# A change to a kernel

A Trainium2 kernel in Tile. Each change is traced through the code before it is run; then its result is given, and at the end why.

## The inputs

From the reference program:

~~~python
D_MODEL = 1024
BATCH = 1
SEQ = 256
DEPTH = 2
D_PLE = 256
SB_HEADS = 8
SB_HEAD_DIM = 64
SB_WIDTH = SB_HEADS * SB_HEAD_DIM
MLA_HEADS = 4
MLA_NOPE_DIM = 128
MLA_ROPE_DIM = 64
MLA_QK_DIM = MLA_NOPE_DIM + MLA_ROPE_DIM
MLA_V_DIM = 128
MLA_WIDTH = MLA_HEADS * MLA_V_DIM
Q_LORA = 256
KV_LORA = 128
D_MIX = SB_WIDTH + MLA_WIDTH
IN_COLS = 3 * SB_WIDTH + Q_LORA + KV_LORA + MLA_ROPE_DIM
D_FF = 2816
ROPE_THETA = 10000.0
EPS = 1e-6
Q_BLOCK = 128
kernel_name = "hybrid_stickbreak_mla_macaron_ple"
_drawn_inputs = setup_inputs
def setup_inputs(seed: int = 0) -> dict:
    key = jax.random.key(seed)
    ks = iter(jax.random.split(key, 32))
    def w(shape, fan_in):
        return jax.random.normal(next(ks), shape, jnp.float32) * (fan_in ** -0.5)
    def gain(shape):
        return 1.0 + 0.02 * jax.random.normal(next(ks), shape, jnp.float32)
    L = DEPTH
    return {
        "x": jax.random.normal(next(ks), (BATCH, SEQ, D_MODEL), jnp.float32),
        "p": jax.random.normal(next(ks), (DEPTH, BATCH, SEQ, D_PLE), jnp.float32),
        "ffn1_norm": gain((L, D_MODEL)),
        "ffn1_w_gate": w((L, D_MODEL, D_FF), D_MODEL),
        "ffn1_w_up": w((L, D_MODEL, D_FF), D_MODEL),
        "ffn1_w_down": w((L, D_FF, D_MODEL), D_FF),
        "mix_norm": gain((L, D_MODEL)),
        "w_in": w((L, D_MODEL, IN_COLS), D_MODEL),
        "q_lat_norm": gain((L, Q_LORA)),
        "w_uq": w((L, Q_LORA, MLA_HEADS * MLA_QK_DIM), Q_LORA),
        "kv_lat_norm": gain((L, KV_LORA)),
        "w_ukv": w((L, KV_LORA, MLA_HEADS * (MLA_NOPE_DIM + MLA_V_DIM)), KV_LORA),
        "sb_out_norm": gain((L, SB_WIDTH)),
        "mla_out_norm": gain((L, MLA_WIDTH)),
        "w_out": w((L, D_MIX, D_MODEL), D_MIX),
        "ffn2_norm": gain((L, D_MODEL)),
        "ffn2_w_gate": w((L, D_MODEL, D_FF), D_MODEL),
        "ffn2_w_up": w((L, D_MODEL, D_FF), D_MODEL),
        "ffn2_w_down": w((L, D_FF, D_MODEL), D_FF),
        "ple_norm": gain((L, D_MODEL)),
        "w_ple_gate": w((L, D_MODEL, D_MODEL), D_MODEL),
        "w_ple_proj": w((L, D_PLE, D_MODEL), D_PLE),
        "final_norm": gain((D_MODEL,)),
    }
def setup_inputs(seed=0):
    import zlib
    import numpy as np
    out = dict(_drawn_inputs(seed))
    spreads = {}
    factors = {'ffn1_norm': 4.897,
     'q_lat_norm': 6.059,
     'kv_lat_norm': 3.285,
     'sb_out_norm': 18.246,
     'mla_out_norm': 18.037,
     'ffn2_norm': 7.793,
     'ple_norm': 64.0,
     'final_norm': 7.952}
    for name, (base, spread) in spreads.items():
        noise = np.random.default_rng([zlib.crc32(name.encode()), seed]).standard_normal(out[name].shape)
        drawn = base * np.exp(spread * noise) if base else spread * noise
        out[name] = __import__('jax').numpy.asarray(drawn.astype(out[name].dtype))
    for name, factor in factors.items():
        out[name] = (out[name] * factor).astype(out[name].dtype)
    return out
~~~

## The kernel

This version passes the check below. Parts that the changes do not touch are left out, as marked.

~~~python
import itertools
import math
from contextlib import ExitStack
import concourse.bass as bass
import concourse.tile as tile
from concourse import mybir
from concourse._compat import with_exitstack
F32 = mybir.dt.float32
F32R = mybir.dt.float32r
BF16 = mybir.dt.bfloat16
AF = mybir.ActivationFunctionType
ALU = mybir.AluOpType
AX = mybir.AxisListType
PSUM = bass.MemoryType.PSUM
P = 128
T = 256
DM = 1024
KC = DM // P
DFF = 2816
NBLK = -(-DFF // 512)
DEPTH = 2
EPS = 1e-6
BIG = 2.0**126
UNIT = 2048
PIECE = 1024
WARM = 11
SEVEN = (1, 2)
F_TAGS = ("sbq", "sbk", "v", "vm", "n0h", "n0l", "n1h", "n1l", "f4h", "f4l", "f5h", "f5l")
G_FFN1, G_MIX, G_Q, G_KV, G_SB, G_MLA, G_FFN2, G_PLE = 0, 8, 16, 18, 19, 23, 27, 35
G_LAYER = 43
C_ID, C_MSB, C_MMLA, C_TRI, C_NEG, C_FOLD = range(0, 6 * 128, 128)
C_COS, C_SIN, C_KCS = range(6 * 128, 12 * 128, 256)
C_ALL = 12 * 128
@with_exitstack
def trunk(ctx: ExitStack, tc: tile.TileContext, xT, xr, pT, w, gains, fgain, consts, out):
    nc = tc.nc
    pool = lambda name, bufs=1, **k: ctx.enter_context(tc.tile_pool(name=name, bufs=bufs, **k))
    cpool = pool("const")
    raw_p = pool("raw", 6)
    w_p = pool("w", 6)
    x_p = pool("x", 2)
    h_p = pool("h", 1)
    at_p = f_p = pool("att", 1)
    tp = pool("tmp", 2)
    ps = pool("ps", 8, space=PSUM)
    def bank(name):
        return ps.tile([P, 512], F32, tag="A", name=name)
    def pair(name):
        return bank(name).rearrange("p (a b) -> p a b", a=2)
    def bc(t, n):
        return t.unsqueeze(1).to_broadcast([P, n, T])
    table = [nc.scalar.preload_act_table_set("natural_log_exp_and_others")]
    g_sb = cpool.tile([P, DEPTH * G_LAYER + KC], F32, name="g_sb")
    nc.scalar.dma_start(g_sb, gains)
    h = h_p.tile([P, 2, DM], F32, tag="h", name="h")
    ones = cpool.tile([P, P], F32, name="ones")
    nc.gpsimd.memset(ones, 1.0)
    warm = bank("warm")
    for _ in range(WARM):
        nc.tensor.matmul(warm[:, :P], ones, ones, start=True, stop=True)
    c_sb = cpool.tile([P, C_ALL - 4 * P], F32, name="c_sb")
    c_r = cpool.tile([P, 5 * P], F32R, name="c_r")
    ident = c_sb[:, 0:P]
    fold, cosT, sinT, kcs = (c_sb[:, c - 4 * P : c - 4 * P + n] for c, n in ((C_FOLD, P), (C_COS, T), (C_SIN, T), (C_KCS, T)))
    id_r, msb_r, mmla_r, tri_r, neg_r = (c_r[:, i * P : (i + 1) * P] for i in range(5))
    def load_ident():
        after(nc.sync.dma_start(c_sb[:, 0:P], consts[:, C_ID : C_ID + P]), newest_load[0])
    def load_consts():
        c = tp.tile([P, 768], F32, tag="w2", name="c")[:, : 5 * P]
        after(nc.sync.dma_start(c, consts[:, 0 : 5 * P]), newest_load[0])
        after(nc.sync.dma_start(c_sb[:, P:], consts[:, C_FOLD:]), newest_load[0])
        nc.vector.tensor_copy(c_r, c)
    def after(later, earlier):
        tc.add_manual_dep(later.ins, earlier.ins.name, mybir.DependencyInfo(mybir.DependencyClass.NoSync, mybir.DependencyReason.DATA), reason="order")
    def logs_after(i):
        table[0] = nc.scalar.preload_act_table_set("natural_log_exp_and_others")
        after(table[0], i)
    at = [0]
# ... lines 79 to 81 left out
    class Unit:
        def __init__(self, nk, cols=None, sub=1, cut=1, again=None):
            self.u = at[0] if again is None else again.u
            at[0] += again is None
            self.cols = cols or UNIT // nk
            self.per = max(1, PIECE // self.cols)
            self.sub, self.cut = sub, cut
            self.parts, self.here = {}, set()
        def load(self, q, i):
            name = f"{self.u}_{q}_{i}_{next(ids)}"
            if q not in self.parts:
                self.parts[q] = tuple(w_p.tile([P, PIECE], F32R, tag=f"w{e}", name=f"w{e}{name}") for e in "hl")
            n = PIECE // self.sub
            wh, wl = (t[:, i * n : (i + 1) * n] for t in self.parts[q])
            r = raw_p.tile([P, PIECE], F32, tag="raw", name=f"raw{name}")[:, :n]
# ... lines 97 to 108 left out
        def ready(self):
            for k in range(UNIT // self.cols):
                self.at(k, 0, 0)
            return self
        def at(self, k, c0, c1):
            q, o = k // self.per, k % self.per * self.cols
            i = o * self.sub // PIECE
            if (q, i) not in self.here:
                self.here.add((q, i))
                self.load(q, i)
            return tuple(t[:, o + c0 : o + c1] for t in self.parts[q])
    class Seven:
        def __init__(self):
            self.u = at[0]
            at[0] += 2
            self.raw = {}
        def load(self, i):
            self.raw[i] = raw_p.tile([P, PIECE], F32, tag="raw", name=f"raw7_{self.u}_{i}")
            newest_load[0] = nc.sync.dma_start(self.raw[i], w[self.u + i // 2, :, i % 2 * PIECE : (i % 2 + 1) * PIECE])
        def sum(self, o, a, b, op=ALU.add):
            nc.vector.tensor_tensor(self.raw[o], self.raw[a], self.raw[b], op)
        def parts(self, i):
            r, name = self.raw[i], f"{self.u}_{i}_{next(ids)}"
            wh, wl = (w_p.tile([P, PIECE], F32R, tag=f"w{e}", name=f"w{e}7_{name}") for e in "hl")
            newest_wh[0] = nc.scalar.activation(wh, r, AF.Copy)
            nc.vector.tensor_tensor(wl, r, wh.bitcast(F32), ALU.subtract)
            return wh, wl
# ... lines 136 to 150 left out
    pe = [0.0]
    def soon(us, f):
        due.append((pe[0] + us, len(due), f))
    def tick(us):
        pe[0] += us
        while due and min(due)[0] <= pe[0]:
            i = min(due)
            due.remove(i)
            i[2]()
    def flush():
        while due:
            i = min(due)
            due.remove(i)
            i[2]()
    newest_mm = [None]
    def mm3(o, a, b, start, stop, **kw):
        (ah, al), (bh, bl) = a, b
        nc.tensor.matmul(o, ah, bh, start=start, stop=False, **kw)
        nc.tensor.matmul(o, ah, bl, start=False, stop=False, **kw)
        newest_mm[0] = nc.tensor.matmul(o, al, bh, start=False, stop=stop, **kw)
        tick(0.36 if o.shape[-1] <= T else 0.68)
    def both(x, *ix):
        return tuple(t[ix] for t in x)
    def tok(x, k, t):
        return both(x, slice(None), k, slice(t * P, (t + 1) * P))
    def pair_mm(o, u, x, between=None):
        for j in range(2):
            if j and between is not None:
                between()
            for k in range(KC):
                mm3(o[:, j], u.at(k, j * P, (j + 1) * P), both(x, slice(None), k), k == 0, k == KC - 1)
    def wide(us):
        return lambda k: us[k // 4].at(k % 4, 0, 512)
    def tok_mm(o, w_of, x, t, ks=range(KC)):
        for k in ks:
            mm3(o, tok(x, k, t), w_of(k), k == 0, k == KC - 1, skip_group_check=True)
    def wt(tag, name, n=2, width=T):
        return tp.tile([P, 768], F32, tag=tag, name=name)[:, : n * width].rearrange("p (a b) -> p a b", a=n)
    def flat(tag, name, dtype=F32):
        return tp.tile([P, 768 if dtype == F32 else 1536], dtype, tag=tag, name=name)[:, :512]
    def half(f):
        return slice(f * 512, (f + 1) * 512)
    def split(x, src, c, gcol, name, ts=slice(0, T)):
        xh, xl = x
        g = g_sb[:, gcol : gcol + 1]
        return (
            nc.scalar.activation(xh[:, c, ts], src, AF.Copy, scale=g),
            nc.vector.scalar_tensor_tensor(xl[:, c, ts], src, g, xh[:, c, ts].bitcast(F32), op0=ALU.mult, op1=ALU.subtract),
        )
    def new_x(name):
        return tuple(x_p.tile([P, KC, T], F32R, tag=f"x{s}", name=f"{name}{s}") for s in "hl")
    newest = [None, None]
    def rsqrt(v, shape, tag, name, **kw):
        y = tp.tile(shape, F32, tag=f"y{tag}", name=f"y_{name}", **kw)
        after(nc.scalar.activation(y, v, AF.Ln), table[0])
        newest[0] = nc.scalar.activation(y, y, AF.Exp, scale=-0.5)
        nc.vector.tensor_tensor(v, v, y, ALU.mult)
        nc.vector.scalar_tensor_tensor(v, v, -0.5, y, op0=ALU.mult, op1=ALU.mult)
        nc.vector.scalar_tensor_tensor(v, v, 1.5, y, op0=ALU.add, op1=ALU.mult)
        return v
    def mean(v, s, n):
        nc.vector.tensor_scalar(v, s, 1.0 / n, EPS, op0=ALU.mult, op1=ALU.add)
    class Norm:
        def __init__(self, name):
            self.name = name
            self.ss = tp.tile([P, 2, 3], F32, tag="hss", name=f"hss_{name}")
            self.parts = [0, 0]
            self.r = tp.tile([P, 2], F32, tag="hr", name=f"hr_{name}")
        def add(self, t, c):
            i = self.parts[t]
            self.parts[t] += 1
            junk = flat("w3", f"junk_{self.name}_{t}{i}", BF16)[:, : c.stop - c.start]
            return nc.scalar.activation(junk, h[:, t, c], AF.Square, accum_out=self.ss[:, t, i : i + 1])
        def done(self, t):
            v = self.r[:, t : t + 1]
            nc.vector.tensor_tensor(v, self.ss[:, t, 0:1], self.ss[:, t, 1:2], ALU.add)
            if self.parts[t] == 3:
                nc.vector.tensor_tensor(v, v, self.ss[:, t, 2:3], ALU.add)
            mean(v, v, DM)
            rsqrt(v, [P, 1], "r", f"{self.name}{t}")
        def col(self, t):
            return self.r[:, t : t + 1]
        def rows(self):
            d = wt("w1", f"dg_{self.name}")
            s = bank(f"rw_{self.name}")
            for t in range(2):
                nc.vector.tensor_scalar_mul(d[:, t, :P], ident, self.col(t))
                nc.tensor.matmul(s[:, t * P : (t + 1) * P], ones, d[:, t, :P], start=t == 0, stop=True, skip_group_check=True)
            v = tp.tile([P, T], F32, tag="rstd", name=f"r_{self.name}", bufs=1)
            nc.scalar.copy(v, s[:, :T])
            return v
    def turn_h(x, t, n, gcol, name):
        a = bank(f"xt{t}{n}_{name}")
        behind = newest_mm[0]
        for j in range(4):
            c = 4 * n + j
            after(nc.tensor.transpose(a[:, j * P : (j + 1) * P], h[:, t, c * P : (c + 1) * P], ident), behind)
        for j in range(4):
            c = 4 * n + j
            split(x, a[:, j * P : (j + 1) * P], c, gcol + c, name, slice(t * P, (t + 1) * P))
    def column(r, name):
        d = wt("w1", f"col_{name}")
        nc.vector.tensor_tensor(d[:, :, :P], r.rearrange("p (a b) -> p a b", a=2), ident.unsqueeze(1).to_broadcast([P, 2, P]), ALU.mult)
        c = tp.tile([P, 2], F32, tag="col", name=f"c_{name}")
        nc.vector.reduce_sum(c, d[:, :, :P], axis=AX.X)
        return c
    def down_mm(d, u, j, x, k, t, first, last):
        for n in range(2):
            mm3(d[t][n], tok(x, k, t), u.at(j, n * 512, (n + 1) * 512), first, last, skip_group_check=True)
    def four(name):
        return [[bank(f"{name}{t}{n}") for n in range(2)] for t in range(2)]
    def residual(x, n, d, t, scale, tag, gcol, wait=(1.2, 1.9)):
        for f in range(2):
            c = half(f)
            nc.vector.scalar_tensor_tensor(h[:, t, c], d[t][f], scale, h[:, t, c], op0=ALU.mult, op1=ALU.add)
            soon(wait[f], lambda f=f: turn_h(x, t, f, gcol, tag))
        for f in range(2):
            n.add(t, half(f))
        n.done(t)
    def lagging(chunks, d, x, scale, tag, gcol, lag, first=True):
        nx, nn = new_x(f"x_{tag}"), Norm(tag)
        N = len(chunks)
        for i in range(N + lag):
            for t, c in ((0, i), (1, i - lag)):
                if 0 <= c < N:
                    u, j, k = chunks[c]
                    down_mm(d, u, j, x(k), x.at(k), t, first and c == 0, c == N - 1)
                    if c == N - 1:
                        residual(nx, nn, d, t, scale, tag, gcol)
        return nx, nn
    class Of:
        def __init__(self, x):
            self.x = x
        def __call__(self, k):
            return self.x
        def at(self, k):
            return k
    class Gates:
        def __init__(self, tag):
            self.tag, self.f, self.s, self.turned = tag, {}, {}, {}
        def block(self, i):
            if i not in self.f:
                n = 4 if i < NBLK - 1 else 2
                self.f[i] = tuple(
                    f_p.tile([P, 4, T], F32R, tag=F_TAGS[2 * i + (q == "l")], name=f"f{q}_{self.tag}_{i}")[:, :n] for q in "hl"
                )
            return self.f[i]
        def __call__(self, k):
            return self.block(k // 4)
        def at(self, k):
            return k % 4
        def sums(self, i):
            a, b = self.turned[i, 0], self.turned[i, 1]
            lo, hi = slice(0, 2), slice(2, 4)
            e = SEVEN.index(i)
            out = tuple(f_p.tile([P, 4, T], F32R, tag=f"s{e}{q}", name=f"s{q}_{self.tag}_{i}") for q in "hl")
            two = [wt(f"w{2 + k}", f"sum{k}_{self.tag}_{i}") for k in range(2)]
            s1, s2, s3, s4 = (two[k // 2][:, k % 2].rearrange("p (a b) -> p a b", a=2) for k in range(4))
            nc.scalar.copy(s3, b[:, lo])
            nc.vector.tensor_tensor(s1, s3, b[:, hi], ALU.subtract)
            nc.vector.tensor_tensor(s2, s1, a[:, lo], ALU.subtract)
            nc.vector.tensor_tensor(s3, a[:, lo], s3, ALU.subtract)
            nc.vector.tensor_tensor(s4, s2, a[:, hi], ALU.add)
            for k in range(2):
                sh, sl = both(out, slice(None), slice(2 * k, 2 * k + 2))
                nc.scalar.activation(sh, two[k], AF.Copy)
                nc.vector.tensor_tensor(sl, two[k], sh.bitcast(F32), ALU.subtract)
            self.s[i] = out
        def seven(self, i):
            f, s = self.f[i], self.s[i]
            t0, t1 = slice(0, P), slice(P, T)
            def of(p, j):
                if p in (1, 2, 4):
                    return both(f, slice(None), j + 2 * (p != 1), t1 if p == 4 else t0)
                return both(s, slice(None), {5: 0, 6: 1, 7: 2, 3: 3}[p], slice(j * P, (j + 1) * P))
            return of
        def add(self, i, t, pr, more):
            f = self.block(i)
            n = 4 if i < NBLK - 1 else 2
            def go():
                a = bank(f"ft_{self.tag}_{i}{t}")[:, : n * P]
                behind = newest_mm[0]
                for j in range(n):
                    after(nc.tensor.transpose(a[:, j * P : (j + 1) * P], pr[:, j * P : (j + 1) * P], ident), behind)
                a = a.rearrange("p (a b) -> p a b", a=n)
                ks = slice(2 if i in SEVEN and t else 0, n)
                fh, fl = both(f, slice(None), ks, slice(t * P, (t + 1) * P))
                nc.scalar.activation(fh, a[:, ks], AF.Copy)
                nc.vector.tensor_tensor(fl, a[:, ks], fh.bitcast(F32), ALU.subtract)
                self.turned[i, t] = a
                if i in SEVEN and t:
                    self.sums(i)
            soon(1.3 + 0.9 * t + more, go)
    def seven_mm(banks, x_of, ops, first, last):
        for p, (wh, wl) in ops:
            for j in range(2):
                c = slice(j * 512, (j + 1) * 512)
                mm3(banks[p], x_of(p, j), (wh[:, c], wl[:, c]), first(p) and j == 0, last(p) and j == 1, skip_group_check=True)
    def ffn(x, n, tag, gcol, between=None, feed=None):
        gates = Gates(tag)
        def gated(i, t, g, u, m=512):
            s = flat("w0", f"s_{tag}_{i}{t}")[:, :m]
            silu = nc.scalar.activation(s, g, AF.Silu, scale=n.col(t))
            def rest(more=0.0):
                pr = flat("w1", f"pr_{tag}_{i}{t}")[:, :m]
                nc.vector.scalar_tensor_tensor(pr, u, n.col(t), s, op0=ALU.mult, op1=ALU.mult)
                gates.add(i, t, pr, more)
            return silu, rest
        for i in range(NBLK):
            last = i == NBLK - 1
            g = [bank(f"g_{tag}_{i}{t}") for t in range(2)]
            sub = {"sub": 2} if feed and i == 0 else {}
            wg = wide([Unit(4, **sub) for _ in range(2)])
            if last:
                for k in range(KC):
                    for t in range(2):
                        tok_mm(g[t], wg, x, t, (k,))
                for t in range(2):
                    silu, rest = gated(i, t, g[t][:, 0:T], g[t][:, T : 2 * T], T)
                    rest()
                logs_after(silu)
                continue
            u = [bank(f"u_{tag}_{i}{t}") for t in range(2)]
            wu = wide([Unit(4, **sub) for _ in range(2)])
            if i == 0 and feed:
# ... lines 376 to 384 left out
            else:
# ... lines 386 to 392 left out
                            tok_mm(g[t], wg, x, t, (k,))
                if i == 1 and feed:
                    load_consts()
                    exp = newest[0]
                    for t in range(2):
                        silu, r = gated(0, t, first[0][t], first[1][t])
                        after(silu, exp)
                        r(4.5)
                rests = [gated(i, t, g[t], u[t])[1] for t in range(2)]
                for k in range(KC):
                    for t in range(2):
                        tok_mm(u[t], wu, x, t, (k,))
            for r in rests:
                r()
        d = four(f"d_{tag}")
        def block(i):
            us = [Unit(2) for _ in range(2 if i < NBLK - 1 else 1)]
            return [(us[k // 2], k % 2, 4 * i + k) for k in range(2 * len(us))]
        def plain(chunks, first=False):
            for c, (u, j, k) in enumerate(chunks):
                for t in range(2):
                    down_mm(d, u, j, gates(k), gates.at(k), t, first and c == 0, False)
        head = block(0)
        plain(head[:2], True)
        flush()
        plain(head[2:])
        p = {2: d[0][0], 3: d[0][1], 4: d[1][0]}
        p.update((i, bank(f"p{i}_{tag}")) for i in (1, 5, 6, 7))
        own = (1, 5, 6, 7)
        rest = None
        for i in SEVEN:
            seven_mm(p, gates.seven(i), Seven().operands(), lambda q: q in own and i == SEVEN[0], lambda q: q in own and i == SEVEN[-1])
            if rest is None:
                rest = [c for b in (NBLK - 1, 3, 4) for c in block(b)]
            plain(rest[:3])
            rest = rest[3:]
        def to_h(t, f, src):
            c = half(f)
            nc.vector.scalar_tensor_tensor(h[:, t, c], src, 0.5, h[:, t, c], op0=ALU.mult, op1=ALU.add)
# ... lines 432 to 444 left out
    def mix(x, n, L, g0):
        st = {}
        sbq = at_p.tile([P, 4, T], F32, tag="sbq", name=f"sbq{L}")
        sbk = at_p.tile([P, 4, T], F32, tag="sbk", name=f"sbk{L}")
        def keep(t, i, o, s):
            nc.vector.scalar_tensor_tensor(t[:, i : i + 2], o, s, bc(rstd, 2), op0=ALU.mult, op1=ALU.mult)
        W = 384
        ov = om = None
        def diagonal(b):
            return b.rearrange("p (a b) -> p a b", a=2)[:, :, 0:P]
        def twice(m):
            return m.unsqueeze(1).to_broadcast([P, 2, P])
        def sb_scores(hp):
            st[hp] = zs = [bank(f"z{L}_{hp}_{e}") for e in range(2)]
            rows = [slice(64 * e, 64 * e + 64) for e in range(2)]
            for z, r in zip(zs, rows):
                nc.tensor.matmul(z[:, 0:T], sbk[r, hp, 0:P], sbq[r, hp], start=True, stop=True, skip_group_check=True)
            for z, r in zip(zs, rows):
                nc.tensor.matmul(z[:, T:W], sbk[r, hp, P:T], sbq[r, hp, P:T], start=False, stop=True, skip_group_check=True)
            for z in zs:
                nc.tensor.matmul(diagonal(z), id_r, twice(msb_r), start=False, stop=True, skip_group_check=True)
            b = wt("w0", f"abs{L}{hp}", 2, W)
            for e, z in enumerate(zs):
                nc.scalar.activation(b[:, e], z[:, 0:W], AF.Abs)
            b2 = wt("w1", f"eabs{L}{hp}", 2, W)
            nc.scalar.activation(b2, b, AF.Exp, scale=-1.0)
            lp = wt("w2", f"lp{L}{hp}", 2, W)
            nc.scalar.activation(lp, b2, AF.Ln, bias=1.0)
            m = wt("w0", f"n{L}{hp}", 2, W)
            for e, z in enumerate(zs):
                nc.vector.scalar_tensor_tensor(m[:, e], z[:, 0:W], 0.0, lp[:, e], op0=ALU.max, op1=ALU.add)
            st["n", hp] = mh, ml = [at_p.tile([P, 4, T], F32R, tag=f"n{hp % 2}{q}", name=f"n{q}{L}{hp}").rearrange("p a b -> p (a b)")[:, : 2 * W].rearrange("p (a b) -> p a b", a=2) for q in "hl"]
            nc.scalar.activation(mh, m, AF.Copy)
            nc.vector.tensor_tensor(ml, m, mh.bitcast(F32), ALU.subtract)
        def sb_tail(hp):
            m = st["n", hp]
            st["a", hp] = a = wt("w3", f"a{L}{hp}", 2, W)
            for e, z in enumerate(st[hp]):
                for q in m:
                    nc.tensor.matmul(z[:, 0:W], tri_r, q[:, e], start=False, stop=True, skip_group_check=True)
                for q in m:
                    nc.tensor.matmul(z[:, P:T], neg_r, q[:, e, T:W], start=False, stop=True, skip_group_check=True)
                nc.scalar.activation(a[:, e], z[:, 0:W], AF.Exp)
        def sb_values(hp):
            a = st["a", hp]
            for e in range(2):
                first = hp == 0 and e == 0
                c = slice((2 * hp + e) * 64, (2 * hp + e) * 64 + 64)
                nc.tensor.matmul(ov[0][:, c], a[:, e, 0:P], v[:, 0, c], start=first, stop=True, skip_group_check=True)
                nc.tensor.matmul(ov[1][:, c], a[:, e, P:T], v[:, 0, c], start=first, stop=True, skip_group_check=True)
                nc.tensor.matmul(ov[1][:, c], a[:, e, T:W], v[:, 1, c], start=False, stop=True, skip_group_check=True)
        va = [bank(f"v{L}_{t}") for t in range(2)]
        v = at_p.tile([P, 2, 512], F32, tag="v", name=f"v{L}")
# ... lines 498 to 521 left out
        lat = at_p.tile([P, 4, T], F32, tag="s0h", name=f"lat{L}")
        cq, ckv = lat[:, 0:2], lat[:, 2:3]
        nc.vector.tensor_tensor(cq, la, bc(rstd, 2), ALU.mult)
        xlat = tuple(at_p.tile([P, 4, T], F32R, tag=g, name=f"xq{g}{L}") for g in ("s0l", "s1h"))
        xq, xkv = both(xlat, slice(None), slice(0, 2)), both(xlat, slice(None), slice(2, 3))
        for c in range(2):
            split(xq, cq[:, c], c, g0 + G_Q + c, f"q{L}")
        sb_tail(1)
        sb_scores(3)
        ov = [bank(f"ov{L}_{t}") for t in range(2)]
        sb_values(0)
        la = pair(f"ckv{L}")
        pair_mm(la, Unit(KC), x)
        nc.vector.tensor_tensor(ckv[:, 0], la[:, 0], rstd, ALU.mult)
        split(xkv, ckv[:, 0], 0, g0 + G_KV, f"kv{L}")
        rk = tp.tile([P, T], F32, tag="rk", name=f"rk{L}", bufs=1)
        nc.gpsimd.tensor_tensor(rk, rstd, kcs, ALU.mult)
        krt = tp.tile([P, T], F32, tag="krt", name=f"krt{L}", bufs=1)
# ... lines 540 to 544 left out
        sqq = tp.tile([P, 2, T], F32, tag="sq", name=f"sqq{L}")
        nc.scalar.activation(sqq, cq, AF.Square)
        sqk = tp.tile([P, 2, T], F32, tag="sq", name=f"sqk{L}")[:, 0]
# ... lines 548 to 558 left out
        kr = at_p.tile([P, T], F32, tag="kr", name=f"kr{L}")
        nc.vector.tensor_copy(kr, f[:, :T])
        def token_norm(src, name):
            ss = tp.tile([P, 2], F32, tag="tss", name=f"tss_{name}")
            for t in range(2):
                junk = wt("w0", f"junk{t}_{name}")
                nc.scalar.activation(junk, src[t].rearrange("p (a b) -> p a b", a=2), AF.Square, accum_out=ss[:, t : t + 1])
            mean(ss, ss, 512)
            r = rsqrt(ss, [P, 2], "t", name)
            out = []
            for t in range(2):
                o = wt(f"w{1 + t}", f"on{t}_{name}").rearrange("p a b -> p (a b)")
                newest[1] = nc.vector.tensor_scalar_mul(o, src[t], r[:, t : t + 1])
                out.append(o)
            return out
        def turned(o, c0, gcol, name, parts=(0, 1)):
            for i in parts:
                a = pair(f"yt{i}_{name}")
                for j in range(2):
                    c = 2 * i + j
                    for t in range(2):
                        nc.tensor.transpose(a[:, j, t * P : (t + 1) * P], o[t][:, c * P : (c + 1) * P], ident)
                for j in range(2):
                    c = 2 * i + j
                    split(y, a[:, j], c0 + c, gcol + c, name)
        sb_values(2)
        sb_values(3)
        y = new_x(f"y{L}")
        on = token_norm(ov, f"sb{L}")
        u = Unit(2)
        qs = [pair(f"uq{L}_{i}") for i in range(4)]
# ... lines 590 to 592 left out
        qn = at_p.tile([P, 4, T], F32, tag="sbq", name=f"qn{L}")
        for i in range(2):
            nc.vector.tensor_tensor(qn[:, 2 * i : 2 * i + 2], qs[i], bc(rq, 2), ALU.mult)
        rc = tp.tile([P, 2, T], F32, tag="rc", name=f"rc{L}", bufs=1)
# ... lines 597 to 602 left out
        qr = at_p.tile([P, 4, T], F32, tag="s1l", name=f"qr{L}")[:, 0:2]
        nc.gpsimd.tensor_tensor(qr, r1, r2, ALU.add)
        u = Unit(1, 1024)
        kn = at_p.tile([P, 4, T], F32, tag="sbk", name=f"kn{L}")
        for i in range(2):
            a = pair(f"kn{L}_{i}")
            for j in range(2):
                m = 2 * i + j
                mm3(a[:, j], u.at(0, m * P, (m + 1) * P), both(xkv, slice(None), 0), True, True)
            nc.vector.tensor_tensor(kn[:, 2 * i : 2 * i + 2], a, bc(rkv, 2), ALU.mult)
        ckvT = column(rkv, f"kv{L}")
        vm = at_p.tile([P, 2, 512], F32, tag="vm", name=f"vm{L}")
        for t in range(2):
            a = bank(f"vm{L}_{t}")
            mm3(a, both(xkv, slice(None), 0, slice(t * P, (t + 1) * P)), u.at(0, 512, 1024), True, True)
            nc.scalar.activation(vm[:, t], a, AF.Copy, scale=ckvT[:, t : t + 1])
        SC = 192.0**-0.5
        mx, nb, sm, ri = (at_p.tile([P, 2, 4], F32, tag=n, name=f"{n}{L}") for n in ("mx", "nb", "sm", "ri"))
        def mla_scores(hp):
            heads = [(2 * hp + e, slice(64 * e, 64 * e + 64), bank(f"s{L}_{2 * hp + e}")) for e in range(2)]
            for hd, r, s in heads:
                st["s", hd] = s
                nc.tensor.matmul(s[:, 0:P], qn[:, hd, 0:P], kn[:, hd, 0:P], start=True, stop=True, skip_group_check=True)
                nc.tensor.matmul(s[:, P:W], qn[:, hd, P:T], kn[:, hd], start=False, stop=True, skip_group_check=True)
            for hd, r, s in heads:
                nc.tensor.matmul(s[:, 0:P], qr[r, hp, 0:P], kr[r, 0:P], start=False, stop=True, skip_group_check=True)
            for hd, r, s in heads:
                nc.tensor.matmul(s[:, P:W], qr[r, hp, P:T], kr[r], start=False, stop=True, skip_group_check=True)
            for hd, r, s in heads:
                nc.tensor.matmul(diagonal(s), id_r, twice(mmla_r), start=False, stop=True, skip_group_check=True)
        def mla_probs(hp):
            ss = [st["s", 2 * hp + e] for e in range(2)]
            st["p", hp] = ex = wt("w3", f"ex{L}{hp}", 2, W)
            parts = [(e, t, c, 2 * hp + e) for e in range(2) for t, c in ((0, slice(0, P)), (1, slice(P, W)))]
            for e, t, c, hd in parts:
                nc.vector.reduce_max(mx[:, t, hd : hd + 1], ss[e][:, c], axis=AX.X)
            hs = slice(2 * hp, 2 * hp + 2)
            nc.vector.tensor_scalar_mul(nb[:, :, hs], mx[:, :, hs], -SC)
            for e, t, c, hd in parts:
                nc.scalar.activation(ex[:, e, c], ss[e][:, c], AF.Exp, scale=SC, bias=nb[:, t, hd : hd + 1], accum_out=sm[:, t, hd : hd + 1])
        def mla_turn(hp):
            ex = st["p", hp]
            st["t", hp] = pt = wt("w2", f"pt{L}{hp}", 2, W)
            for e in range(2):
                s = bank(f"pt{L}_{hp}_{e}")
                for b in range(3):
                    nc.tensor.transpose(s[:, b * P : (b + 1) * P], ex[:, e, b * P : (b + 1) * P], ident)
                nc.scalar.copy(pt[:, e], s[:, 0:W])
        def mla_values(hp):
            pt = st["t", hp]
            for e in range(2):
                hd = 2 * hp + e
                c = slice(hd * P, (hd + 1) * P)
                nc.tensor.matmul(om[0][:, c], pt[:, e, 0:P], vm[:, 0, c], start=hd == 0, stop=True, skip_group_check=True)
                nc.tensor.matmul(om[1][:, c], pt[:, e, P:T], vm[:, 0, c], start=hd == 0, stop=True, skip_group_check=True)
                nc.tensor.matmul(om[1][:, c], pt[:, e, T:W], vm[:, 1, c], start=False, stop=True, skip_group_check=True)
        turned(on, 0, g0 + G_SB, f"sb{L}")
        mla_scores(0)
        mla_scores(1)
        mla_probs(0)
        mla_probs(1)
        nc.vector.reciprocal(ri, sm)
        d = four(f"wo{L}_")
        om = []
        def turn():
            mla_turn(0)
            mla_turn(1)
        def values():
            om.extend(bank(f"om{L}_{i}") for i in range(2))
            mla_values(0)
            mla_values(1)
        us = [Unit(2) for _ in range(4)]
        for u in us[:3]:
            u.ready()
        def out_mm(u, k0):
            for j in range(2):
                for t in range(2):
                    down_mm(d, u, j, y, k0 + j, t, k0 + j == 0, False)
        soon(2.6, turn)
        soon(4.0, values)
        out_mm(us[0], 0)
        flush()
        ov = []
        for t in range(2):
            o = wt("w3", f"os{L}_{t}").rearrange("p a b -> p (a b)")
# ... lines 688 to 692 left out
            )
            ov.append(o)
        on = token_norm(ov, f"mla{L}")
        fence[:] = newest
        for i in range(2):
            soon(4.0 + 0.7 * i, lambda i=i: turned(on, 4, g0 + G_MLA, f"mla{L}", (i,)))
        out_mm(us[1], 2)
        flush()
        fence[:] = None, None
        rest = [(us[2 + i // 2], i % 2, 4 + i) for i in range(4)]
        return lagging(rest, d, Of(y), 1.0, f"mix{L}", g0 + G_FFN2, 4, False)
    def ple_inputs(L):
        pr = at_p.tile([P, 4, T], F32, tag="s0h", name=f"p{L}")[:, 0:2]
        nc.sync.dma_start(pr, pT[L])
        xp = tuple(at_p.tile([P, 4, T], F32R, tag=g, name=f"xp{g}{L}")[:, 0:2] for g in ("s0l", "s1h"))
        nc.scalar.activation(xp[0], pr, AF.Copy)
        nc.vector.tensor_tensor(xp[1], pr, xp[0].bitcast(F32), ALU.subtract)
        return xp
    def ple(x, n, xp, L, gcol):
        last = gcol is None
        if last:
            nx = None
            fg = f_p.tile([P, DM], F32, tag="f4h", name="fg")
            nc.sync.dma_start(fg, fgain)
            hg = x_p.tile([P, 2, DM], F32, tag="xh", name="hg")
# ... lines 718 to 721 left out
        for f in range(2):
# ... lines 723 to 728 left out
            for t in range(2):
                step = 256 if last and f == t == 1 else 512
                for a in range(0, 512, step):
# ... lines 732 to 741 left out
                    nc.vector.tensor_tensor(m, v[t][:, p], s, ALU.mult)
                    nc.vector.tensor_tensor(hc, m, hc, ALU.add)
                    nn.add(t, slice(c.start + a, c.start + a + step))
                    if last:
                        nc.vector.tensor_tensor(hg[:, t, c.start + a : c.start + a + step], hc, fg[:, c.start + a : c.start + a + step], ALU.mult)
                    else:
                        soon(4.4 if f == 0 else 2.8, lambda t=t, f=f: turn_h(nx, t, f, gcol, f"e{L}"))
        logs_after(sig)
        for t in range(2):
            nn.done(t)
# ... lines 752 to 775 left out
    def square(t, f):
        after(n.add(t, half(f)), newest_wh[0])
    for L in range(DEPTH):
        g0 = L * G_LAYER
# ... lines 780 to 784 left out
def _chunks(a):
    import numpy as np
    return np.ascontiguousarray(a.reshape(-1, P, a.shape[-1]).transpose(1, 0, 2))
def _weights(i):
    import numpy as np
    def cols(w, m):
        return w[:, m].reshape(-1, P, len(m)).transpose(1, 0, 2).reshape(P, -1)
    ar = np.arange
    units = []
    for L in range(DEPTH):
        def wide(w, m):
            units.extend(cols(w[k : k + 512], m) for k in range(0, DM, 512))
        def ffn(n):
            wg, wu, wd = (i[f"{n}_w_{s}"][L] for s in ("gate", "up", "down"))
            for j in range(NBLK - 1):
                m = ar(512 * j, 512 * j + 512)
                wide(wg, m)
                wide(wu, m)
            m = ar(DFF - 256, DFF)
            wide(np.concatenate([wg[:, m], wu[:, m]], axis=1), ar(512))
            def down(b):
                units.extend(cols(wd[k : k + 256], ar(DM)) for k in range(512 * b, min(512 * b + 512, DFF), 256))
            def seven(b):
                for k in (512 * b, 512 * b + 256):
                    units.append(np.concatenate([cols(wd[k : k + 256], ar(c, c + 512)) for c in (0, 512)], axis=1))
            down(0)
            seven(SEVEN[0])
            for b in (NBLK - 1, 3, 4):
                down(b)
            seven(SEVEN[1])
# ... lines 815 to 839 left out
def _gains(i):
    import numpy as np
    names = ("ffn1_norm", "mix_norm", "q_lat_norm", "kv_lat_norm", "sb_out_norm", "mla_out_norm", "ffn2_norm", "ple_norm")
    g = [i[n][L].reshape(-1, P) for L in range(DEPTH) for n in names] + [i["final_norm"].reshape(-1, P)]
    return np.ascontiguousarray(np.concatenate(g).T)
# ... lines 845 to 863 left out
def kernel(**inputs):
# ... lines 865 to 878 left out
    args = [nc.dram_tensor(f"in_{n}", a.shape, mybir.dt.from_np(a.dtype), kind="ExternalInput").ap() for n, a in arrays.items()]
    out = nc.dram_tensor("out_h", (2, P, DM), F32, kind="ExternalOutput").ap()
# ... lines 881 to 886 left out
~~~

## The check

Each version is built for the chip and then run in the instruction-level simulator with its race detector on. The run must end, and the outputs must be finite and agree with the reference within bounds. A version can fail by a data race, a semaphore race, a deadlock, NaN or inf, wrong values, a read of memory that it has not written, or a refusal by the build. The simulator fills memory that was never written with NaN and refuses most reads of bytes that still belong to an earlier tile. Tile gives a tile its slot at its first write; tiles of one tag take their slots in the order in which the code first writes them, while other ready work may be reordered; a deadlock over slots is found when the kernel is built.

## Change 1, to the kernel above

~~~diff
--- before.py
+++ after.py
@@ -42,9 +42,12 @@
     h_p = pool("h", 1)
     at_p = f_p = pool("att", 1)
     tp = pool("tmp", 2)
-    ps = pool("ps", 8, space=PSUM)
+    ps = pool("ps", 6, space=PSUM)
+    ps2 = pool("ps2", 1, space=PSUM)
     def bank(name):
         return ps.tile([P, 512], F32, tag="A", name=name)
+    def banks2(name):
+        return ps2.tile([P, 1024], F32, tag="B", name=name).rearrange("p (a b) -> p a b", a=2)
     def pair(name):
         return bank(name).rearrange("p (a b) -> p a b", a=2)
     def bc(t, n):
@@ -191,11 +194,13 @@
     def half(f):
         return slice(f * 512, (f + 1) * 512)
     def split(x, src, c, gcol, name, ts=slice(0, T)):
-        xh, xl = x
         g = g_sb[:, gcol : gcol + 1]
+        xh, xl = (q[:, c, ts] for q in x)
+        if len(src.shape) > 2:
+            xh, xl = (q.rearrange("p (e b) -> p e b", e=2) for q in (xh, xl))
         return (
-            nc.scalar.activation(xh[:, c, ts], src, AF.Copy, scale=g),
-            nc.vector.scalar_tensor_tensor(xl[:, c, ts], src, g, xh[:, c, ts].bitcast(F32), op0=ALU.mult, op1=ALU.subtract),
+            nc.scalar.activation(xh, src, AF.Copy, scale=g),
+            nc.vector.scalar_tensor_tensor(xl, src, g, xh.bitcast(F32), op0=ALU.mult, op1=ALU.subtract),
         )
     def new_x(name):
         return tuple(x_p.tile([P, KC, T], F32R, tag=f"x{s}", name=f"{name}{s}") for s in "hl")
@@ -239,15 +244,19 @@
             v = tp.tile([P, T], F32, tag="rstd", name=f"r_{self.name}", bufs=1)
             nc.scalar.copy(v, s[:, :T])
             return v
-    def turn_h(x, t, n, gcol, name):
-        a = bank(f"xt{t}{n}_{name}")
-        behind = newest_mm[0]
-        for j in range(4):
-            c = 4 * n + j
-            after(nc.tensor.transpose(a[:, j * P : (j + 1) * P], h[:, t, c * P : (c + 1) * P], ident), behind)
-        for j in range(4):
-            c = 4 * n + j
-            split(x, a[:, j * P : (j + 1) * P], c, gcol + c, name, slice(t * P, (t + 1) * P))
+    def turn(o, parts, behind=None):
+        for i, src in enumerate(parts):
+            for e in range(2):
+                r = slice(64 * e, 64 * e + 64)
+                m = nc.tensor.transpose(o[:, e, 64 * i : 64 * i + 64], src[r], ident[r, r])
+                if behind is not None:
+                    after(m, behind)
+                behind = m
+    def turn_h(x, t, gcol, name):
+        a = banks2(f"xt{t}_{name}")
+        turn(a, [h[:, t, c * P : (c + 1) * P] for c in range(KC)], newest_mm[0])
+        for c in range(KC):
+            split(x, a[:, :, c * 64 : (c + 1) * 64], c, gcol + c, name, slice(t * P, (t + 1) * P))
     def column(r, name):
         d = wt("w1", f"col_{name}")
         nc.vector.tensor_tensor(d[:, :, :P], r.rearrange("p (a b) -> p a b", a=2), ident.unsqueeze(1).to_broadcast([P, 2, P]), ALU.mult)
@@ -259,11 +268,11 @@
             mm3(d[t][n], tok(x, k, t), u.at(j, n * 512, (n + 1) * 512), first, last, skip_group_check=True)
     def four(name):
         return [[bank(f"{name}{t}{n}") for n in range(2)] for t in range(2)]
-    def residual(x, n, d, t, scale, tag, gcol, wait=(1.2, 1.9)):
+    def residual(x, n, d, t, scale, tag, gcol, wait=1.9):
         for f in range(2):
             c = half(f)
             nc.vector.scalar_tensor_tensor(h[:, t, c], d[t][f], scale, h[:, t, c], op0=ALU.mult, op1=ALU.add)
-            soon(wait[f], lambda f=f: turn_h(x, t, f, gcol, tag))
+        soon(wait, lambda: turn_h(x, t, gcol, tag))
         for f in range(2):
             n.add(t, half(f))
         n.done(t)
@@ -305,7 +314,7 @@
             e = SEVEN.index(i)
             out = tuple(f_p.tile([P, 4, T], F32R, tag=f"s{e}{q}", name=f"s{q}_{self.tag}_{i}") for q in "hl")
             two = [wt(f"w{2 + k}", f"sum{k}_{self.tag}_{i}") for k in range(2)]
-            s1, s2, s3, s4 = (two[k // 2][:, k % 2].rearrange("p (a b) -> p a b", a=2) for k in range(4))
+            s1, s2, s3, s4 = (two[k // 2][:, k % 2].rearrange("p (a e b) -> p a e b", a=2, e=2) for k in range(4))
             nc.scalar.copy(s3, b[:, lo])
             nc.vector.tensor_tensor(s1, s3, b[:, hi], ALU.subtract)
             nc.vector.tensor_tensor(s2, s1, a[:, lo], ALU.subtract)
@@ -324,23 +333,22 @@
                     return both(f, slice(None), j + 2 * (p != 1), t1 if p == 4 else t0)
                 return both(s, slice(None), {5: 0, 6: 1, 7: 2, 3: 3}[p], slice(j * P, (j + 1) * P))
             return of
-        def add(self, i, t, pr, more):
+        def add(self, i, prs, more):
             f = self.block(i)
             n = 4 if i < NBLK - 1 else 2
             def go():
-                a = bank(f"ft_{self.tag}_{i}{t}")[:, : n * P]
-                behind = newest_mm[0]
-                for j in range(n):
-                    after(nc.tensor.transpose(a[:, j * P : (j + 1) * P], pr[:, j * P : (j + 1) * P], ident), behind)
-                a = a.rearrange("p (a b) -> p a b", a=n)
-                ks = slice(2 if i in SEVEN and t else 0, n)
-                fh, fl = both(f, slice(None), ks, slice(t * P, (t + 1) * P))
-                nc.scalar.activation(fh, a[:, ks], AF.Copy)
-                nc.vector.tensor_tensor(fl, a[:, ks], fh.bitcast(F32), ALU.subtract)
-                self.turned[i, t] = a
-                if i in SEVEN and t:
+                o = banks2(f"ft_{self.tag}_{i}")
+                turn(o, [pr[:, j * P : (j + 1) * P] for j in range(n) for pr in prs], newest_mm[0])
+                a = o[:, :, : n * P].rearrange("p e (c t b) -> p t c e b", c=n, t=2)
+                for t in range(2):
+                    ks = slice(2 if i in SEVEN and t else 0, n)
+                    fh, fl = (q[:, ks, t * P : (t + 1) * P].rearrange("p c (e b) -> p c e b", e=2) for q in f)
+                    nc.scalar.activation(fh, a[:, t, ks], AF.Copy)
+                    nc.vector.tensor_tensor(fl, a[:, t, ks], fh.bitcast(F32), ALU.subtract)
+                    self.turned[i, t] = a[:, t]
+                if i in SEVEN:
                     self.sums(i)
-            soon(1.3 + 0.9 * t + more, go)
+            soon(1.9 + more, go)
     def seven_mm(banks, x_of, ops, first, last):
         for p, (wh, wl) in ops:
             for j in range(2):
@@ -348,13 +356,17 @@
                 mm3(banks[p], x_of(p, j), (wh[:, c], wl[:, c]), first(p) and j == 0, last(p) and j == 1, skip_group_check=True)
     def ffn(x, n, tag, gcol, between=None, feed=None):
         gates = Gates(tag)
-        def gated(i, t, g, u, m=512):
-            s = flat("w0", f"s_{tag}_{i}{t}")[:, :m]
-            silu = nc.scalar.activation(s, g, AF.Silu, scale=n.col(t))
+        def gated(i, g, u, m=512, behind=None):
+            ss = [flat("w0", f"s_{tag}_{i}{t}")[:, :m] for t in range(2)]
+            for t in range(2):
+                silu = nc.scalar.activation(ss[t], g[t], AF.Silu, scale=n.col(t))
+                if behind is not None:
+                    after(silu, behind)
             def rest(more=0.0):
-                pr = flat("w1", f"pr_{tag}_{i}{t}")[:, :m]
-                nc.vector.scalar_tensor_tensor(pr, u, n.col(t), s, op0=ALU.mult, op1=ALU.mult)
-                gates.add(i, t, pr, more)
+                prs = [flat("w1", f"pr_{tag}_{i}{t}")[:, :m] for t in range(2)]
+                for t in range(2):
+                    nc.vector.scalar_tensor_tensor(prs[t], u[t], n.col(t), ss[t], op0=ALU.mult, op1=ALU.mult)
+                gates.add(i, prs, more)
             return silu, rest
         for i in range(NBLK):
             last = i == NBLK - 1
@@ -365,9 +377,8 @@
                 for k in range(KC):
                     for t in range(2):
                         tok_mm(g[t], wg, x, t, (k,))
-                for t in range(2):
-                    silu, rest = gated(i, t, g[t][:, 0:T], g[t][:, T : 2 * T], T)
-                    rest()
+                silu, rest = gated(i, [a[:, 0:T] for a in g], [a[:, T : 2 * T] for a in g], T)
+                rest()
                 logs_after(silu)
                 continue
             u = [bank(f"u_{tag}_{i}{t}") for t in range(2)]
@@ -393,17 +404,12 @@
                             tok_mm(g[t], wg, x, t, (k,))
                 if i == 1 and feed:
                     load_consts()
-                    exp = newest[0]
-                    for t in range(2):
-                        silu, r = gated(0, t, first[0][t], first[1][t])
-                        after(silu, exp)
-                        r(4.5)
-                rests = [gated(i, t, g[t], u[t])[1] for t in range(2)]
+                    gated(0, *first, behind=newest[0])[1](4.5)
+                rest = gated(i, g, u)[1]
                 for k in range(KC):
                     for t in range(2):
                         tok_mm(u[t], wu, x, t, (k,))
-            for r in rests:
-                r()
+            rest()
         d = four(f"d_{tag}")
         def block(i):
             us = [Unit(2) for _ in range(2 if i < NBLK - 1 else 1)]
@@ -417,7 +423,8 @@
         flush()
         plain(head[2:])
         p = {2: d[0][0], 3: d[0][1], 4: d[1][0]}
-        p.update((i, bank(f"p{i}_{tag}")) for i in (1, 5, 6, 7))
+        two = banks2(f"p_{tag}")
+        p.update(((1, bank(f"p1_{tag}")), (5, two[:, 0]), (6, bank(f"p6_{tag}")), (7, two[:, 1])))
         own = (1, 5, 6, 7)
         rest = None
         for i in SEVEN:
@@ -528,7 +535,8 @@
             split(xq, cq[:, c], c, g0 + G_Q + c, f"q{L}")
         sb_tail(1)
         sb_scores(3)
-        ov = [bank(f"ov{L}_{t}") for t in range(2)]
+        ov = banks2(f"ov{L}")
+        ov = [ov[:, t] for t in range(2)]
         sb_values(0)
         la = pair(f"ckv{L}")
         pair_mm(la, Unit(KC), x)
@@ -571,16 +579,13 @@
                 newest[1] = nc.vector.tensor_scalar_mul(o, src[t], r[:, t : t + 1])
                 out.append(o)
             return out
-        def turned(o, c0, gcol, name, parts=(0, 1)):
-            for i in parts:
-                a = pair(f"yt{i}_{name}")
-                for j in range(2):
-                    c = 2 * i + j
-                    for t in range(2):
-                        nc.tensor.transpose(a[:, j, t * P : (t + 1) * P], o[t][:, c * P : (c + 1) * P], ident)
-                for j in range(2):
-                    c = 2 * i + j
-                    split(y, a[:, j], c0 + c, gcol + c, name)
+        def turned(o, c0, gcol, name):
+            a = banks2(f"yt_{name}")
+            turn(a, [o[t][:, c * P : (c + 1) * P] for c in range(4) for t in range(2)])
+            a = a.rearrange("p e (c t b) -> p c t e b", c=4, t=2)
+            for c in range(4):
+                for t in range(2):
+                    split(y, a[:, c, t], c0 + c, gcol + c, name, slice(t * P, (t + 1) * P))
         sb_values(2)
         sb_values(3)
         y = new_x(f"y{L}")
@@ -610,6 +615,7 @@
                 m = 2 * i + j
                 mm3(a[:, j], u.at(0, m * P, (m + 1) * P), both(xkv, slice(None), 0), True, True)
             nc.vector.tensor_tensor(kn[:, 2 * i : 2 * i + 2], a, bc(rkv, 2), ALU.mult)
+        turned(on, 0, g0 + G_SB, f"sb{L}")
         ckvT = column(rkv, f"kv{L}")
         vm = at_p.tile([P, 2, 512], F32, tag="vm", name=f"vm{L}")
         for t in range(2):
@@ -643,11 +649,13 @@
         def mla_turn(hp):
             ex = st["p", hp]
             st["t", hp] = pt = wt("w2", f"pt{L}{hp}", 2, W)
+            o = banks2(f"pt{L}_{hp}")
+            turn(o, [ex[:, e, b * P : (b + 1) * P] for e in range(2) for b in range(3)])
             for e in range(2):
-                s = bank(f"pt{L}_{hp}_{e}")
-                for b in range(3):
-                    nc.tensor.transpose(s[:, b * P : (b + 1) * P], ex[:, e, b * P : (b + 1) * P], ident)
-                nc.scalar.copy(pt[:, e], s[:, 0:W])
+                nc.scalar.copy(
+                    pt[:, e].rearrange("p (b e c) -> p b e c", b=3, e=2),
+                    o[:, :, e * 192 : (e + 1) * 192].rearrange("p e (b c) -> p b e c", b=3),
+                )
         def mla_values(hp):
             pt = st["t", hp]
             for e in range(2):
@@ -656,7 +664,6 @@
                 nc.tensor.matmul(om[0][:, c], pt[:, e, 0:P], vm[:, 0, c], start=hd == 0, stop=True, skip_group_check=True)
                 nc.tensor.matmul(om[1][:, c], pt[:, e, P:T], vm[:, 0, c], start=hd == 0, stop=True, skip_group_check=True)
                 nc.tensor.matmul(om[1][:, c], pt[:, e, T:W], vm[:, 1, c], start=False, stop=True, skip_group_check=True)
-        turned(on, 0, g0 + G_SB, f"sb{L}")
         mla_scores(0)
         mla_scores(1)
         mla_probs(0)
@@ -664,11 +671,12 @@
         nc.vector.reciprocal(ri, sm)
         d = four(f"wo{L}_")
         om = []
-        def turn():
+        def turns():
             mla_turn(0)
             mla_turn(1)
         def values():
-            om.extend(bank(f"om{L}_{i}") for i in range(2))
+            o = banks2(f"om{L}")
+            om.extend(o[:, t] for t in range(2))
             mla_values(0)
             mla_values(1)
         us = [Unit(2) for _ in range(4)]
@@ -678,7 +686,7 @@
             for j in range(2):
                 for t in range(2):
                     down_mm(d, u, j, y, k0 + j, t, k0 + j == 0, False)
-        soon(2.6, turn)
+        soon(2.6, turns)
         soon(4.0, values)
         out_mm(us[0], 0)
         flush()
@@ -694,8 +702,7 @@
             ov.append(o)
         on = token_norm(ov, f"mla{L}")
         fence[:] = newest
-        for i in range(2):
-            soon(4.0 + 0.7 * i, lambda i=i: turned(on, 4, g0 + G_MLA, f"mla{L}", (i,)))
+        soon(4.3, lambda: turned(on, 4, g0 + G_MLA, f"mla{L}"))
         out_mm(us[1], 2)
         flush()
         fence[:] = None, None
@@ -744,8 +751,8 @@
                     nn.add(t, slice(c.start + a, c.start + a + step))
                     if last:
                         nc.vector.tensor_tensor(hg[:, t, c.start + a : c.start + a + step], hc, fg[:, c.start + a : c.start + a + step], ALU.mult)
-                    else:
-                        soon(4.4 if f == 0 else 2.8, lambda t=t, f=f: turn_h(nx, t, f, gcol, f"e{L}"))
+                    elif f:
+                        soon(2.8, lambda t=t: turn_h(nx, t, gcol, f"e{L}"))
         logs_after(sig)
         for t in range(2):
             nn.done(t)
~~~

### Trace

1. Hunks in order.
- Pools: `ps` (tag A, one bank a tile) goes from 8 slots to 6; new `ps2` (tag B, [P,1024] fp32, two banks) has 1 slot; `banks2` added.
- `split`: accepts a 3-D source, viewing xh/xl as (e, 64).
- `turn`: two 64-row transposes per block, one into each bank of a B tile; `turn_h` covers 8 chunks.
- `residual`: one `turn_h` per t.
- `sums`: s1..s4 become 4-D views.
- `Gates.add`: both t in one B tile.
- `gated`: both t together; callers adapted.
- ffn `p`: 5 and 7 in a B tile, 1 and 6 in A.
- `ov` moves to B.
- `turned`: one B tile, moved ahead of `column`.
- `mla_turn`, `om`: B tiles; `turn` renamed `turns`.
- `ple`: `turn_h` only at f=1.

2. PSUM space: 6 × 2 KiB + 4 KiB = 16 KiB a partition, exactly 8 banks. It fits.

3. Is `turn` legal, and do its row tiles collide? `src[r]` is [64,128], `ident[r, r]` is [64,64], and the output is [128,64]; both inputs start at partition 0 or 64, so the row positions match. The Trainium skill, "TensorE: Matmul & The Clock Gate", asks that the tile position match the operands' start partitions, which holds. e=0 writes only bank 0 and e=1 only bank 1, so the two row tiles within `turn` never share a bank. For i=7 the columns are 448:512, inside the bank. A B bank is reused between full-row matmuls and half-row transposes only across tiles, with readers in between.

4. Layouts. `turn_h`: a[:, e, 64c+b] = h[64e+b, t, cP+p], and the destination token is tP+64e+b. `Gates.add`: the part index is 2j+t, matching `(c t b)`; for n=2 it spans 256 = `n * P` columns. `turned`: index 2c+t, matching. `mla_turn`: index 3e+b gives columns 192e+64b, and pt column b·128+64e'+c. All four agree. `sums`: `b[:, lo]` has shape (2,2,64), equal to s3's view, with three free dims. Each `tensor_tensor` takes one PSUM input at most: `s1 = s3 - b[:, hi]`, `s3 = a[:, lo] - s3`. In `scalar_tensor_tensor` of `split` the operands are 3-D with two free dims.

5. Does tag A suffice in the ffn gate loop? Block i holds g0,g1,u0,u1, 4 slots. g is freed by Silu, u by `rest()`. In steady state g(i+1) takes the 2 spare slots and u(i+1) takes those freed by g(i). No cycle.

6. The feed case, where block 0's Silu is deferred. Block 0 holds 4 slots (`first`) until `gated(0, *first, ...)`, which is traced in block 1 after the g(1) matmuls. g(1) takes slots 5 and 6. u(1) needs g(0) freed by Silu of block 0, which depends on `n.col` and the Exp, not on u(1). The slots come free. Lines 376 to 392 are left out. If a `turn_h` fires there, it now uses B, not A. The feed branch must set `rest` under the new name or skip the `rest()` call, and those lines are unseen; the diff contains no hunk there.

7. That needs a closer look. Before the change, `for r in rests: r()` ran after both branches, so lines 376 to 384 bound `rests` for `i == 0 and feed` (an empty sequence fits, since block 0 is gated later). After the change the statement is `rest()` at the same indentation, after the if/else. No hunk touches old lines 376 to 384: the hunk at 365 has 9 old lines, ending at 373, and the next begins at 393. `rest` is local to `ffn` (assigned by `rest = gated(i, g, u)[1]`, `rest = None`). At i=0 with feed, `rest` has not been assigned by any printed line. If the hidden branch ends in `continue` (it keeps `first` and defers gating), the statement is skipped; otherwise tracing raises an unbound name. The deciding lines are left out, so no verdict rests on this.

8. ffn down phase, tag A: d takes 4, p1 and p6 take 2, 6 in all. Are g(5) banks free? They are released by Silu and the product, both traced before `four`. `plain(head[:2])` writes all four d; g(5) holds 2 at most. By `flush()` the `go` calls on B have all run, before `two` is created; `sums(1)` and `sums(2)` read their B tile inside the same `go`. So `two` obtains B after the last ft tile's readers finish.

9. Does `two` block `turn_h`? `two` is read by the closing combination (lines 432 to 444, left out), then `lagging` fires `residual` and `turn_h` at the last chunk. `to_h` precedes. The readers of p5 and p7 must be traced before the `turn_h` can matter; the one B slot passes on only after them, so they are ordered first. For t=0, `turn_h` waits for B while t=1 matmuls go to d, which do not touch B.

10. mix, tag B sequence: ov, yt_sb, pt0, pt1, om, yt_mla, xt0, xt1. ov is first written in `sb_values(0)`, after the previous xt tiles are split. It is freed after `token_norm(ov)` multiplies. yt_sb reads `on` (w1, w2 tags), which was written from ov, so ov is released first. pt0 is freed by ScalarE copies, then pt1. om is written after pt1's copies; `mla_values` reads SBUF `pt`. om is freed in lines 688 to 692. The chain is linear.

11. mix, tag A. z tiles: 2 per hp, live from `sb_scores` until `sb_tail`. At `sb_tail(1); sb_scores(3)`, z(2) and z(3) are live, 4 slots; previously ov took 2 more and la 1. Now la makes 5, and one more (f or a norm bank) makes 6. Earlier, z(1), z(2) and la with va lie in lines 498 to 521, left out. Later `qs` holds 4 pairs; two are read for `qn`, two for r1/r2, before `kn`. MLA scores hold 4 banks s0..s3, then d needs 4: two spare slots go to d00, d01; the rest wait on `mla_probs(0)`, traced earlier and independent of d. `mla_turn` and `om` no longer need A, so d's 4 plus anything pending fit.

12. Moved `turned(on, 0, ...)`: it now precedes `column`, whose `wt("w1")` is a further w1 tile. `on[0]` is w1 with 2 slots; its readers are traced earlier than before, which only shortens its life. `y` is created before. `mla_turn`'s w2 tiles pt0 and pt1 follow `on[1]`'s release.

13. SBUF w0/w1 in `gated`: ss takes both w0 slots, prs both w1 slots. In the feed case ss(0) is freed by the prs(0) products, traced at once. prs(1) waits for the transposes of prs(0), scheduled at +6.4 µs. The u(1) loop ticks 16 × 0.68 = 10.9 µs before `rest()`, so `go(0)` is traced first. In steady state `go(i)` fires at +1.9 µs inside block i+1's g loop. For last block 5, prs(5) follows go(4), fired in its g loop. `sums` uses w2/w3, unchanged.

14. `ple`: A holds gate and projection banks, at most 4 per f by the printed names; lines 723 to 728 and 732 to 741 are left out. `turn_h` at f=1 reads all of h[:, t], and both halves were written in earlier traced lines.

15. Forecast: no printed line shows a fault. The riskiest new access is the pair of half-row transposes, closed by `o[:, e, ...]` placing each row tile in its own bank. Remaining risk lies in slot pressure with 6 A slots in unseen stretches of `mix` and `ple`, then in the binding of `rest`. A pass is expected, with deadlock the next most likely.

Verdict before the run: it passes the check (chance of passing: 60 in 100).

### Result

The version passed the check.

## Why change 1 passed

A near version failed with a data race:

~~~text
PsumBankConflict: PSUM bank conflict (core 0): PE WRITE(ft_a0_00_476) and the earlier PE WRITE(ft_a0_00_476) both use PSUM bank 7, partitions 0-31, and nothing orders them: the earlier instruction is PE instruction #192 and engine PE is only synchronized with PE instructions through #119. PSUM collision: two Tensor Engine matmuls from different row tiles (stationary operands at SBUF partitions 0 and 64, tiling mode 64x128) write the same PSUM bank quadrant (partitions 0-127 and 0-127) without ordering. The PE array runs different row tiles of one tiling mode concurrently; on trn2 this is NRT error 1004 (PSUM_COLLISION) at 4 or more fp32 columns per matmul and silently wrong sums at 1-2 colum [cut]
~~~

From that version to this one (the hunks that bear on the fault; 9 others are left out):

~~~diff
--- before.py
+++ after.py
@@ -43,7 +43,10 @@
     at_p = f_p = pool("att", 1)
     tp = pool("tmp", 2)
-    ps = pool("ps", 8, space=PSUM)
+    ps = pool("ps", 6, space=PSUM)
+    ps2 = pool("ps2", 1, space=PSUM)
     def bank(name):
         return ps.tile([P, 512], F32, tag="A", name=name)
+    def banks2(name):
+        return ps2.tile([P, 1024], F32, tag="B", name=name).rearrange("p (a b) -> p a b", a=2)
     def pair(name):
         return bank(name).rearrange("p (a b) -> p a b", a=2)
@@ -240,20 +245,17 @@
             nc.scalar.copy(v, s[:, :T])
             return v
-    def turn(banks, parts, behind=None):
-        halves = [slice(0, P // 2), slice(P // 2, P)]
-        for swap in range(2):
-            for two in zip(*parts):
-                for i in range(2):
-                    b, r = (i ^ swap, halves[i]) if not swap else (i, halves[1 - i])
-                    c, src = two[b]
-                    o = nc.tensor.transpose(banks[b][:, c + r.start : c + r.stop], src[r], ident[r, r])
-                    if behind is not None:
-                        after(o, behind)
-                    behind = o
+    def turn(o, parts, behind=None):
+        for i, src in enumerate(parts):
+            for e in range(2):
+                r = slice(64 * e, 64 * e + 64)
+                m = nc.tensor.transpose(o[:, e, 64 * i : 64 * i + 64], src[r], ident[r, r])
+                if behind is not None:
+                    after(m, behind)
+                behind = m
     def turn_h(x, t, gcol, name):
-        a = [bank(f"xt{t}{n}_{name}") for n in range(2)]
-        turn(a, [[(j * P, h[:, t, (4 * n + j) * P : (4 * n + j + 1) * P]) for j in range(4)] for n in range(2)], newest_mm[0])
+        a = banks2(f"xt{t}_{name}")
+        turn(a, [h[:, t, c * P : (c + 1) * P] for c in range(KC)], newest_mm[0])
         for c in range(KC):
-            split(x, a[c // 4][:, c % 4 * P : (c % 4 + 1) * P], c, gcol + c, name, slice(t * P, (t + 1) * P))
+            split(x, a[:, :, c * 64 : (c + 1) * 64], c, gcol + c, name, slice(t * P, (t + 1) * P))
     def column(r, name):
         d = wt("w1", f"col_{name}")
@@ -336,13 +338,13 @@
             n = 4 if i < NBLK - 1 else 2
             def go():
-                a = [bank(f"ft_{self.tag}_{i}{t}")[:, : n * P] for t in range(2)]
-                turn(a, [[(j * P, pr[:, j * P : (j + 1) * P]) for j in range(n)] for pr in prs], newest_mm[0])
+                o = banks2(f"ft_{self.tag}_{i}")
+                turn(o, [pr[:, j * P : (j + 1) * P] for j in range(n) for pr in prs], newest_mm[0])
+                a = o[:, :, : n * P].rearrange("p e (c t b) -> p t c e b", c=n, t=2)
                 for t in range(2):
-                    b = a[t].rearrange("p (a b) -> p a b", a=n)
                     ks = slice(2 if i in SEVEN and t else 0, n)
-                    fh, fl = both(f, slice(None), ks, slice(t * P, (t + 1) * P))
-                    nc.scalar.activation(fh, b[:, ks], AF.Copy)
-                    nc.vector.tensor_tensor(fl, b[:, ks], fh.bitcast(F32), ALU.subtract)
-                    self.turned[i, t] = b
+                    fh, fl = (q[:, ks, t * P : (t + 1) * P].rearrange("p c (e b) -> p c e b", e=2) for q in f)
+                    nc.scalar.activation(fh, a[:, t, ks], AF.Copy)
+                    nc.vector.tensor_tensor(fl, a[:, t, ks], fh.bitcast(F32), ALU.subtract)
+                    self.turned[i, t] = a[:, t]
                 if i in SEVEN:
                     self.sums(i)
~~~

The riskiest place is `turn`, which splits each 128-row transpose into two 64-row ones, with operands at SBUF partitions 0 and 64. The rule is in the Trainium skill, "PSUM — Partial Sum Buffer": two TensorE writes from different row tiles of one tiling mode into one bank × quadrant collide, with error 1004 at 4 or more fp32 columns per matmul. The message states the same rule.

The near version broke it. With `swap` 0, `banks[0]` took `halves[0]`. With `swap` 1, `(i, halves[1 - i])` sent `halves[1]` into that same bank. The message names `ft_a0_00_476`, the t=0 tile of ``bank(f"ft_{self.tag}_{i}{t}")``, for both writes. The pair is likely a `swap` 0 transpose (#192) and a `swap` 1 transpose. The `after(o, behind)` chain is `NoSync`, so it fixes issue order only, and PE was synchronized only through #119.

The passing version keeps that chain but writes `o[:, e, 64 * i : 64 * i + 64]` with `r = slice(64 * e, 64 * e + 64)`. `banks2` views `[P, 1024]` fp32 as two halves of 512 columns, 2 KiB each, so the row tile `e` also selects the bank. The kernel before the change transposed whole 128-row blocks, with no row tiling. PSUM holds 6 + 2 = 8 banks. A chip run: not run.

The trace in hindsight. Step 3 decided it: "e=0 writes only bank 0 and e=1 only bank 1". No step that bears on the verdict was found false.

Steps 6, 7, 9, 10, 11 and 14 rested on left-out lines. Step 7's "so lines 376 to 384 bound `rests`" does not follow: a `continue` in the hidden branch, which the step itself goes on to consider, fits the old code as well, and the pass favours it. Step 14's "at most 4 per f" was a guess. Step 13 assumed a g loop whose headers are left out.

The pass settles both open doubts: six A slots and one B slot build without deadlock, and `rest()` raises no unbound name in the feed case, likely because the hidden branch skips it.

To carry over. When a change splits matmuls or transposes into row tiles (operands starting at partitions 0 and 64), list which row tiles write each PSUM bank. Within one tiling mode, each bank × quadrant should take one row tile unless a real wait or an explicit drain separates the writes; a `NoSync` order edge is neither.
